# A change to a kernel

A Trainium2 kernel in Tile. Each change is traced through the code before it is run; then its result is given, and at the end why.

## The inputs

From the reference program:

~~~python
D_MODEL = 1024
BATCH = 1
SEQ = 512
DEPTH = 1
N_META = 16
GDN_HEADS = 8
GDN_DK = 128
GDN_DV = 128
CONV_WIDTH = 4
CHUNK = 64
ATT_HEADS = 8
ATT_KV_HEADS = 2
ATT_HD = 128
ATT_GROUP = ATT_HEADS // ATT_KV_HEADS
IDX_HEADS = 8
IDX_HD = 64
TOPK_MAX = 256
Q_BLOCK = 128
ROPE_THETA = 10000.0
D_FF = 4 * D_MODEL
EPS = 1e-6
GDN_QK_W = GDN_HEADS * GDN_DK
GDN_V_W = GDN_HEADS * GDN_DV
ATT_Q_W = ATT_HEADS * ATT_HD
ATT_KV_W = ATT_KV_HEADS * ATT_HD
SPLITS = (GDN_QK_W, GDN_QK_W, GDN_V_W, GDN_V_W, GDN_HEADS, GDN_HEADS,
          ATT_Q_W, ATT_KV_W, ATT_KV_W, IDX_HEADS * IDX_HD, IDX_HD, IDX_HEADS,
          D_MODEL, D_MODEL)
N_IN = sum(SPLITS)
kernel_name = "hybrid_gdn_dsa_gated_block"
_drawn_inputs = setup_inputs
def setup_inputs(seed: int = 0) -> dict:
    key = jax.random.key(seed)
    ks = jax.random.split(key, 20)
    f32 = jnp.float32
    def nrm(k, shape, scale):
        return jax.random.normal(k, shape, f32) * scale
    def gain(k, shape):
        return 1.0 + 0.02 * jax.random.normal(k, shape, f32)
    dt = jnp.exp(jax.random.uniform(ks[5], (DEPTH, GDN_HEADS), f32, math.log(1e-3), math.log(1e-1)))
    return {
        "x": jax.random.normal(ks[0], (BATCH, SEQ, D_MODEL), f32),
        "meta_tokens": nrm(ks[1], (N_META, D_MODEL), 1.0),
        "pre_mix_norm": gain(ks[2], (DEPTH, D_MODEL)),
        "w_in": nrm(ks[3], (DEPTH, D_MODEL, N_IN), D_MODEL ** -0.5),
        "conv_w": nrm(ks[4], (DEPTH, CONV_WIDTH, 2 * GDN_QK_W + GDN_V_W), CONV_WIDTH ** -0.5),
        "a_log": jnp.log(jax.random.uniform(ks[6], (DEPTH, GDN_HEADS), f32, 1.0, 16.0)),
        "dt_bias": jnp.log(jnp.expm1(dt)),
        "gdn_norm": gain(ks[7], (DEPTH, GDN_DV)),
        "w_branch_gdn": nrm(ks[8], (DEPTH, GDN_V_W, D_MODEL), GDN_V_W ** -0.5),
        "w_branch_dsa": nrm(ks[9], (DEPTH, ATT_Q_W, D_MODEL), ATT_Q_W ** -0.5),
        "w_out": nrm(ks[10], (DEPTH, D_MODEL, D_MODEL), D_MODEL ** -0.5),
        "post_mix_norm": gain(ks[11], (DEPTH, D_MODEL)),
        "pre_mlp_norm": gain(ks[12], (DEPTH, D_MODEL)),
        "w_up": nrm(ks[13], (DEPTH, D_MODEL, D_FF), D_MODEL ** -0.5),
        "w_down": nrm(ks[14], (DEPTH, D_FF, D_MODEL), D_FF ** -0.5),
        "post_mlp_norm": gain(ks[15], (DEPTH, D_MODEL)),
    }
def setup_inputs(seed=0):
    import zlib
    import numpy as np
    out = dict(_drawn_inputs(seed))
    spreads = {}
    factors = {'gdn_norm': 3.797, 'post_mix_norm': 3.79, 'pre_mlp_norm': 13.824, 'post_mlp_norm': 17.705}
    for name, (base, spread) in spreads.items():
        noise = np.random.default_rng([zlib.crc32(name.encode()), seed]).standard_normal(out[name].shape)
        drawn = base * np.exp(spread * noise) if base else spread * noise
        out[name] = __import__('jax').numpy.asarray(drawn.astype(out[name].dtype))
    for name, factor in factors.items():
        out[name] = (out[name] * factor).astype(out[name].dtype)
    return out
~~~

## The kernel

This version passes the check below. Parts that the changes do not touch are left out, as marked.

~~~python
import math
from contextlib import ExitStack
import numpy as np
import concourse.bass as bass
import concourse.tile as tile
from concourse import mybir
from concourse._compat import with_exitstack
F32 = mybir.dt.float32
F32R = mybir.dt.float32r
I32 = mybir.dt.int32
AF = mybir.ActivationFunctionType
ALU = mybir.AluOpType
AX = mybir.AxisListType
PSUM = bass.MemoryType.PSUM
DRAM = bass.MemoryType.DRAM
P = 128
D = 1024
KT = D // P
NM = 16
L = 512
T = NM + L
HT = T // 2
NH = 8
NT = L // P
DFF = 4096
EPS = 1e-6
BIG = 1e30
TOPK = 128
IDX_H = 8
IDX_D = 64
S4 = {"a": 4 * T, "b": 4 * L}
@with_exitstack
def hybrid_block(ctx: ExitStack, tc: tile.TileContext, io: dict, dbg=None):
    nc = tc.nc
    V, S, G, TE = nc.vector, nc.scalar, nc.gpsimd, nc.tensor
    def pool(name, bufs=1, stack=ctx, **kw):
        return stack.enter_context(tc.tile_pool(name=name, bufs=bufs, **kw))
    def f(ap):
        return ap.bitcast(F32)
    cst = pool("cst")
    wp = pool("wp")
    wk = pool("wk")
# ... lines 43 to 49 left out
    def ptile(name, p=None):
        return (p or pp).tile([P, 512], F32, tag="ps", name=name)
    def stile(name):
        return ptile(name, sp)
    def const(name, shape, dt=F32, tag=None):
        return cst.tile(shape, dt, tag=tag or name, name=name)
    ident = const("ident", [P, P])
    G.memset(ident, 0.0)
    G.affine_select(ident, ident, pattern=[[-1, P]], compare_op=ALU.not_equal, fill=1.0, base=0, channel_multiplier=1)
    tri1 = wk.tile([P, 2, P], F32, tag="tb", name="tri1", bufs=2)
    tri, ones = tri1[:, 0, :], tri1[:, 1, :]
    one = const("one", [P, 1])
    G.memset(one, 1.0)
    G.memset(ones, 1.0)
    G.affine_select(tri, ones, pattern=[[1, P]], compare_op=ALU.is_ge, fill=0.0, base=0, channel_multiplier=-1)
    gT = const("gT", [P, KT])
    nc.sync.dma_start(gT, io["preT"])
# ... lines 67 to 72 left out
    def wload(src, n, name):
        raw = wp.tile([P, 1024], F32, tag="raw", name=f"raw_{name}", bufs=2)
        nc.sync.dma_start(raw[:, :n], src)
        hi = wp.tile([P, 1024], F32R, tag="hl", name=f"hi_{name}", bufs=5)
        lo = wp.tile([P, 1024], F32R, tag="hl", name=f"lo_{name}", bufs=5)
        S.copy(hi[:, :n], raw[:, :n])
        V.tensor_tensor(lo[:, :n], raw[:, :n], f(hi[:, :n]), ALU.subtract)
        return hi, lo
    def rsqrt(out, a, shape, tag):
        p, n = shape
        y, t, h = (wk.tile([P, 40], F32, tag=f"rs_{x}", name=f"{x}_{tag}")[:p, :n] for x in "yth")
# ... lines 84 to 86 left out
        for it in range(3):
            if n == 1:
                V.scalar_tensor_tensor(t, y, y, h, ALU.mult, ALU.mult)
            else:
                V.tensor_tensor(t, y, y, ALU.mult)
                V.tensor_tensor(t, t, h, ALU.mult)
            V.scalar_tensor_tensor(out if it == 2 else y, t, 1.5, y, ALU.add, ALU.mult)
    def negabs(out, a):
        V.tensor_scalar(out.bitcast(I32), a.bitcast(I32), -(2**31), None, ALU.bitwise_or)
    def tokcols(t):
        return (0, NM) if t == 0 else (NM + (t - 1) * P, P)
    nhi = npool.tile([P, KT, T], F32R, name="nhi")
    nlo = npool.tile([P, KT, T], F32R, name="nlo")
    rb = const("rb", [P, T])
    sqs = wk.tile([P, T], F32, tag="ca", name="sqs", bufs=2)
    xr_ = slots.tile([P, KT, T], F32, tag="s1", name="xr")
    for k in range(KT):
# ... lines 104 to 107 left out
        sq = sqs if k == 0 else wk.tile([P, T], F32, tag="ca", name=f"xsq{k}", bufs=2)
        S.activation(sq, xr, AF.Square)
        S.activation(nhi[:, k, :], xr, AF.Copy, scale=gT[:, k : k + 1])
        V.scalar_tensor_tensor(nlo[:, k, :], xr, gT[:, k : k + 1], f(nhi[:, k, :]), ALU.mult, ALU.subtract)
        if k:
            V.tensor_tensor(sqs, sqs, sq, ALU.add)
    def token_scales():
        ssn = stile("ssn")
        rn_a = const("rn_a", [P, 5])
        rn = const("rn", [P, 5])
        V.memset(rn_a, 1.0)
        for t in range(5):
            c, n = tokcols(t)
            TE.matmul(ssn[:n, t : t + 1], sqs[:, c : c + n], one, start=True, stop=True)
        V.tensor_scalar(rn_a[:, 1:5], ssn[:, 1:5], 1.0 / D, EPS, ALU.mult, ALU.add)
        V.tensor_scalar(rn_a[:NM, 0:1], ssn[:NM, 0:1], 1.0 / D, EPS, ALU.mult, ALU.add)
        rsqrt(rn, rn_a, (P, 5), "n")
        def rows():
            pb, pc = stile("pb"), stile("pc")
            for t in range(5):
                c, n = tokcols(t)
                dg = wk.tile([P, P], F32, tag="cb", name=f"dg{t}", bufs=2)
                V.tensor_scalar(dg[:n, :n], ident[:n, :n], rn[:n, t : t + 1], None, ALU.mult)
                if t:
                    TE.matmul(pb[:, c - NM : c - NM + n], ones, dg, start=True, stop=True)
                else:
                    TE.matmul(pc[:, :n], ones[:n, :], dg[:n, :n], start=True, stop=True)
            S.copy(rb[:, :NM], pc[:, :NM])
            S.copy(rb[:, NM:], pb)
        return rn, rows
    def proj_a(w, name, moving=None, m=P, full=True):
        hi, lo = w
        mh, ml, base = moving if moving is not None else (nhi, nlo, 0 if full else NM)
        parts = [(ptile(f"pa_{name}_{i}"), c, HT) for i, c in enumerate((0, HT))] if full else [(ptile(f"pa_{name}"), 0, L)]
        for pt, c, n in parts:
            for k in range(KT):
                ws, ms = slice(k * m, (k + 1) * m), slice(base + c, base + c + n)
                TE.matmul(pt[:m, :n], hi[:, ws], mh[:, k, ms], start=(k == 0), stop=False)
                TE.matmul(pt[:m, :n], hi[:, ws], ml[:, k, ms], start=False, stop=False)
                TE.matmul(pt[:m, :n], lo[:, ws], mh[:, k, ms], start=False, stop=(k == KT - 1))
        return parts
    misc = const("misc", [96, T])
    G.memset(misc[64:96, :], 0.0)
    for pt, c, n in proj_a(w_misc, "misc", m=88):
        S.copy(misc[:88, c : c + n], pt[:88, :n])
    scp = stile("scp")
    for t in range(1, 5):
        c, n = tokcols(t)
# ... lines 156 to 164 left out
    def small(name, n=5):
        return const(name, [P, n, NH])
# ... lines 167 to 184 left out
    V.scalar_tensor_tensor(gg, gg, -1.0, ea.rearrange("p (o h) -> p o h", o=1).to_broadcast([P, 5, NH]), ALU.mult, ALU.mult)
    gcp = stile("gcp")
    g4 = gg[:, 1:5, :].rearrange("p a b -> p (a b)")
    TE.matmul(gcp[:, 8:40], tri, g4, start=True, stop=True)
    TE.matmul(gcp[:NM, 0:8], tri[:NM, :NM], gg[:NM, 0, :], start=True, stop=True)
    TE.matmul(gcp[:, 48:80], ones, g4, start=True, stop=True)
    TE.matmul(gcp[:NM, 40:48], ones[:NM, :NM], gg[:NM, 0, :], start=True, stop=True)
    gc, gl = small("gc"), small("gl")
    for dst, o in ((gc, 0), (gl, 40)):
# ... lines 194 to 196 left out
    egc, egl, kts = small("egc"), small("egl"), small("kts")
    S.activation(egc, gc, AF.Exp)
    S.activation(egl, gl, AF.Exp)
    V.tensor_tensor(kts, gl, gc, ALU.subtract)
    S.activation(kts, kts, AF.Exp)
    gtp = stile("gtp")
    TE.transpose(gtp[:32, 0:P], gc[:, 1:5, :].rearrange("p a b -> p (a b)"), ident)
    TE.transpose(gtp[:NH, P : P + NM], gc[:NM, 0, :], ident[:NM, :NM])
    gts = wk.tile([32, P + NM], F32, tag="cb", name="gts", bufs=2)
    V.tensor_copy(gts[:, 0:P], gtp[:32, 0:P])
    V.tensor_copy(gts[:NH, P : P + NM], gtp[:NH, P : P + NM])
    gcd = dr.tile([32, P], F32, name="gcd")
    gcdm = dr.tile([NH, NM], F32, name="gcdm")
    G.dma_start(gcd, gts[:, 0:P])
    G.dma_start(gcdm, gts[:NH, P : P + NM])
    egts = wk.tile([P, T], F32, tag="cb", name="egts", bufs=2)[:32, :P]
    last_exp = S.activation(egts, gts[:, 0:P], AF.Exp)
    egcd = dr.tile([32, P], F32, name="egcd")
    E = slots.tile([P, 32, P], F32, tag="s2", name="E")
    for h in range(NH):
        G.dma_start(E[:, 4 * h : 4 * h + 4, :], gcd.rearrange("(o j h) c -> h o j c", o=1, h=NH)[h].broadcast_to([P, NT, P]))
    G.dma_start(egcd, egts)
    zsp = cst.tile([P, 1024], F32, tag="st", name="zsp", bufs=2)[:NM]
    Em, Lmm = (zsp[:, o : o + P].rearrange("p (h s) -> p h s", s=NM) for o in (768, 896))
    G.dma_start(Em, gcdm.rearrange("(o a) b -> o a b", o=1).broadcast_to([NM, NH, NM]))
    ngc = small("ngc")
    V.tensor_scalar(ngc, gc, -1.0, None, ALU.mult)
    for h in range(NH):
        S.activation(Em[:, h, :], Em[:, h, :], AF.Abs, bias=ngc[:NM, 0, h : h + 1])
    def decay_abs(h):
        for i in range(4 * h, 4 * h + 4):
            S.activation(E[:, i, :], E[:, i, :], AF.Abs, bias=ngc[:, 1 + i % 4, h : h + 1])
    if dbg:
        dbg("misc", misc[:88]); dbg("gc", gc); dbg("beta", beta)
    silu = []
    def conv(g, c0, parts_of, out, name):
        cv = wk.tile([P, T], F32, tag="cv", name=f"cv_{name}", bufs=2)
        for pt, c, n in parts_of:
            S.copy(cv[:, c : c + n], pt[:, :n])
        V.tensor_tensor(cv, cv, rb, ALU.mult)
        y = wk.tile([P, T], F32, tag="y", name=f"cy_{name}", bufs=2)[:, : T - c0]
        S.activation(y, cv[:, c0:], AF.Copy, scale=convw[:, g, 3:4])
        for s in range(1, 4):
            o = max(c0, s)
            V.scalar_tensor_tensor(y[:, o - c0 :], cv[:, o - s : T - s], convw[:, g, 3 - s : 4 - s], y[:, o - c0 :], ALU.mult, ALU.add)
        with tc.issue_after(last_exp.ins):
            silu.append(S.activation(y if out is None else out, y, AF.Silu))
        return y
    kT = slots.tile([P, NH, T], F32, tag="s1", name="kT")
    ssk = const("ssk", [P, 2, 5, 4])
    G.memset(ssk[:, :, 0, :], 1.0)
    rk = const("rk", [P, 2, 5, 4])
    a1, a2, a3 = (small(x) for x in ("a1", "a2", "a3"))
    LD = 4 * (32 * P + 32)
    ld = [dr.tile([16, LD], F32, name=f"ld{x}") for x in range(2)]
    lam = slots.tile([P, 4096], F32, tag="s6", name="lam")
    lhs = slots.tile([P, 32, P], F32, tag="s3", name="lhs")
    lt = lam[:, 0:1024].rearrange("p (r s) -> p r s", s=32)
    XL = lam[:, 1024:3072].rearrange("p (i c) -> p i c", c=64)
    L1 = lam[:, 3072:4096].rearrange("p (i c) -> p i c", c=32)
    def keys(h):
        w = wload(io["w_k"][h], 1024, f"k{h}")
        sq = conv(8 + h, 0, proj_a(w, f"k{h}"), kT[:, h, :], f"k{h}")
        S.activation(sq, kT[:, h, :], AF.Square)
        ps = stile(f"kss{h}")
        for t in range(5):
            c, n = tokcols(t)
            TE.matmul(ps[:n, t : t + 1], sq[:, c : c + n], one, start=True, stop=True)
        x = h // 4
        S.copy(ssk[:, x, 1:5, h % 4], ps[:, 1:5])
        S.copy(ssk[:NM, x, 0, h % 4 : h % 4 + 1], ps[:NM, 0:1])
    def products(x):
        nonlocal last_exp
        h0 = 4 * x
        with tc.issue_after(silu[-1].ins):
            for h in range(h0, h0 + 4):
                e = E[:, 4 * h : 4 * h + 4, :]
                last_exp = S.activation(e, e, AF.Exp, scale=-1.0)
            if x == 0:
                last_exp = S.activation(Em, Em, AF.Exp, scale=-1.0)
        hh = slice(h0, h0 + 4)
        V.tensor_scalar(ssk[:, x], ssk[:, x], EPS, None, ALU.add)
        rsqrt(rk[:, x].rearrange("p a b -> p (a b)"), ssk[:, x].rearrange("p a b -> p (a b)"), (P, 20), f"k{x}")
        V.tensor_tensor(a2[:, :, hh], rk[:, x], beta[:, :, hh], ALU.mult)
        V.tensor_tensor(a1[:, :, hh], a2[:, :, hh], rk[:, x], ALU.mult)
        V.scalar_tensor_tensor(a3[:, :, hh], a1[:, :, hh], -1.0, egc[:, :, hh], ALU.mult, ALU.mult)
        for h in range(h0, h0 + 4):
            gp = stile(f"gp{h}")
            for j in range(NT):
                kt = kT[:, h, NM + j * P : NM + (j + 1) * P]
                TE.matmul(gp[:, j * P : (j + 1) * P], kt, kt, start=True, stop=True)
            for j in range(NT):
                V.scalar_tensor_tensor(lhs[:, 4 * h + j, :], gp[:, j * P : (j + 1) * P], a1[:, 1 + j, h : h + 1], E[:, 4 * h + j, :], ALU.mult, ALU.mult)
        ii = slice(16 * x, 16 * x + 16)
        G.dma_start(ld[x][:, : P * P].rearrange("i (c s) -> c i s", s=P), lhs[:, ii, :])
        for b in range(4):
            q = slice(64 * x + 16 * b, 64 * x + 16 * b + 16)
            G.dma_start(lt[q], ld[x].rearrange("i (b q) -> b i q", b=4)[b][:, : 32 * P].rearrange("i (r c) -> i r c", c=P)[:, :, 0:32])
        for q in range(2):
            r1, r2 = slice(64 * q, 64 * q + 32), slice(64 * q + 32, 64 * q + 64)
            G.tensor_copy(L1[r2, ii, :], lhs[r2, ii, r1])
        G.tensor_copy(XL[64:128, ii, :], lhs[64:128, ii, 0:64])
    for h in range(NH):
        keys(h)
        if h > 3:
            decay_abs(2 * h - 8)
            decay_abs(2 * h - 7)
        if h == 5:
            products(0)
    products(1)
    gpm = stile("gpm")
    for h in range(NH):
        TE.matmul(gpm[:NM, h * NM : (h + 1) * NM], kT[:, h, 0:NM], kT[:, h, 0:NM], start=True, stop=True)
    for h in range(NH):
        V.scalar_tensor_tensor(Lmm[:, h, :], gpm[:NM, h * NM : (h + 1) * NM], a1[:NM, 0, h : h + 1], Em[:, h, :], ALU.mult, ALU.mult)
    G.affine_select(E, E, pattern=[[0, 32], [1, P]], compare_op=ALU.is_ge, fill=0.0, base=0, channel_multiplier=-1)
    xd = dr.tile([2, 4, 16, 32, 32], F32, name="xd")
    yd = dr.tile([2, 4, 16, 32, 32], F32, name="yd")
    lm_ = dr.tile([NH, NM, NM], F32, name="lm_")
    ym_ = dr.tile([NH, NM, NM], F32, name="ym_")
    G.dma_start(lm_.rearrange("h r s -> r h s"), Lmm)
    def substitute(nlane, n, lt, x, tmp):
        G.memset(x, 0.0)
        G.memset(x.rearrange("p a b -> p (a b)")[:, 0 : n * n : n + 1], 1.0)
        for s in range(n - 1):
            a, b = n - 1 - s, s + 1
            tv = tmp[:, : a * b].rearrange("p (a b) -> p a b", b=b)
            V.tensor_tensor(tv, lt[:, s + 1 :, s : s + 1].to_broadcast([nlane, a, b]), x[:, s : s + 1, :b].to_broadcast([nlane, a, b]), ALU.mult)
            V.tensor_tensor(x[:, s + 1 :, :b], x[:, s + 1 :, :b], tv, ALU.subtract)
            yield
        V.tensor_copy(tmp.rearrange("p (a b) -> p a b", b=n), x.rearrange("p a b -> p b a"))
    Ym = const("Ym", [NM, NH, NM])
    Y = [slots.tile([P, S4[x]], F32, tag=f"s4{x}", name=f"Y{x}")[:, :2048].rearrange("p (i c) -> p i c", c=P) for x in "ab"]
    def inverse():
        lx, ltmp = (wk.tile([P, 1024], F32, tag="tb", name=f"sub{x}", bufs=2) for x in range(2))
        xl = lx.rearrange("p (a b) -> p a b", b=32)
        for x in range(2):
            G.memset(Y[x], 0.0)
        G.memset(XL[0:32, :, 32:64], 0.0)
        yield from substitute(P, 32, lt, xl, ltmp)
        for x in range(2):
            lanes = slice(64 * x, 64 * x + 64)
            G.dma_start(yd[x].rearrange("b i r s -> (b i) (r s)"), ltmp[lanes])
            G.dma_start(xd[x].rearrange("b i r s -> (b i) (r s)"), lx[lanes])
        for x in range(2):
            ii = slice(16 * x, 16 * x + 16)
            for b in range(4):
                r = slice(32 * b, 32 * b + 32)
                G.dma_start(Y[x][r, :, r], yd[x, b].rearrange("i s c -> s i c"))
                if b < 3:
                    G.dma_start((XL[r, ii, r] if b < 2 else L1[r, ii]), xd[x, b].rearrange("i r s -> r i s"))
        yield
        zl, zx = (zsp[:NH, o : o + 256].rearrange("p (a b) -> p a b", b=NM) for o in (0, 256))
        G.dma_start(zl, lm_)
        zt = zsp[:NH, 512:768]
        yield from substitute(NH, NM, zl, zx, zt)
        G.dma_start(ym_.rearrange("h s c -> h (s c)"), zt)
        G.dma_start(Ym, ym_.rearrange("h s c -> s h c"))
    inv = inverse()
    def advance(n):
        for _ in range(n):
            next(inv, None)
    vb = slots.tile([P, 32, P], F32, tag="s5", name="vb")
    vbm = cst.tile([NM, NH, P], F32, tag="st", name="vbm", bufs=2)
    for h in range(NH):
        w = wload(io["w_v"][h], 1024, f"v{h}")
        vT = conv(16 + h, 0, proj_a(w, f"v{h}"), None, f"v{h}")
        advance(3)
        ps, pm = stile(f"vtp{h}"), stile(f"vtm{h}")
        for j in range(NT):
            TE.transpose(ps[:, j * P : (j + 1) * P], vT[:, NM + j * P : NM + (j + 1) * P], ident)
        TE.transpose(pm[:NM, 0:P], vT[:, 0:NM], ident)
        for j in range(NT):
            S.mul(vb[:, 4 * h + j, :], ps[:, j * P : (j + 1) * P], a2[:, 1 + j, h : h + 1])
        S.mul(vbm[:, h, :], pm[:NM, 0:P], a2[:NM, 0, h : h + 1])
    qT = slots.tile([P, NH, L], F32, tag="s3", name="qT")
    ssq = const("ssq", [P, NT, NH])
    for h in range(NH):
        w = wload(io["w_q"][h], 1024, f"q{h}")
        q = qT[:, h, :]
        sq = conv(h, NM, proj_a(w, f"q{h}"), q, f"q{h}")
        S.activation(sq, q, AF.Square)
        ps = stile(f"qss{h}")
        for j in range(NT):
            TE.matmul(ps[:, j : j + 1], sq[:, j * P : (j + 1) * P], one, start=True, stop=True)
        S.copy(ssq[:, :, h], ps[:, 0:NT])
        pa = stile(f"qk{h}")
        for j in range(NT):
            c = j * P
            TE.matmul(pa[:, c : c + P], kT[:, h, NM + c : NM + c + P], q[:, c : c + P], start=True, stop=True)
        e = E[:, 4 * h : 4 * h + 4, :]
        V.tensor_tensor(e, pa.rearrange("p (j c) -> p j c", c=P), e, ALU.mult)
        ex = wk.tile([P, L], F32, tag="cc", name=f"qex{h}", bufs=2)
        G.dma_start(ex.rearrange("p (j c) -> p j c", c=P), egcd.rearrange("(o j h) c -> h o j c", o=1, h=NH)[h].broadcast_to([P, NT, P]))
        V.tensor_tensor(q, q, ex, ALU.mult)
        advance(4)
    rq, rqq = small("rq", NT), small("rqq", NT)
    advance(60)
    V.tensor_scalar(ssq, ssq, EPS, None, ALU.add)
    rsqrt(rq.rearrange("p a b -> p (a b)"), ssq.rearrange("p a b -> p (a b)"), (P, 32), "q")
    V.tensor_scalar(rq, rq, float(P) ** -0.5, None, ALU.mult)
    V.scalar_tensor_tensor(rqq, rq, 1.0 / P, rq, ALU.mult, ALU.mult)
    Mt = wk.tile([P, 1024], F32, tag="tb", name="Mt", bufs=2)
    for half in range(2):
        pm, py = stile(f"pm{half}"), stile(f"py{half}")
        for q in range(2):
            r1, r2 = slice(64 * q, 64 * q + 32), slice(64 * q + 32, 64 * q + 64)
            for i in range(16):
                e = half * 16 + i
                TE.matmul(pm[r1, 32 * i : 32 * i + 32], L1[r2, e, :], Y[half][r2, i, r2], start=True, stop=True)
        for q in range(2):
            r1 = slice(64 * q, 64 * q + 32)
            S.copy(Mt[r1, half * 512 : half * 512 + 512], pm[r1, :])
        for q in range(2):
            r1 = slice(64 * q, 64 * q + 32)
            for i in range(16):
                e = half * 16 + i
                TE.matmul(py[r1, 32 * i : 32 * i + 32], (L1 if q else XL)[r1, e, 0:32], Mt[r1, 32 * e : 32 * e + 32], start=True, stop=True)
        for q in range(2):
            r1, r2 = slice(64 * q, 64 * q + 32), slice(64 * q + 32, 64 * q + 64)
            S.mul(Y[half][r1, :, r2], py[r1, :].rearrange("p (a b) -> p a b", b=32), -1.0)
        V.transpose(XL[32:64, half * 16 : half * 16 + 16, 0:32], Y[half][0:32, :, 32:64])
    for qd in range(4):
        pm, py = stile(f"pm2{qd}"), stile(f"py2{qd}")
        M2 = wk.tile([64, 512], F32, tag="tb", name=f"M2{qd}", bufs=2)
        for i in range(8):
            e = qd * 8 + i
            TE.matmul(pm[:64, 64 * i : 64 * i + 64], XL[64:128, e, :], Y[e // 16][64:128, e % 16, 64:128], start=True, stop=True)
        S.copy(M2[:, :512], pm[:64, :])
        for i in range(8):
            e = qd * 8 + i
            TE.matmul(py[:64, 64 * i : 64 * i + 64], XL[0:64, e, :], M2[:, 64 * i : 64 * i + 64], start=True, stop=True)
        S.mul(Y[qd // 2][0:64, qd % 2 * 8 : qd % 2 * 8 + 8, 64:128], py[:64, :].rearrange("p (a b) -> p a b", b=64), -1.0)
    if dbg:
        pass
    def proj_b(src, name, lhs, evac, tiles=range(NT)):
        ws = [wload(src[c], 1024, f"{name}{c}") for c in range(2)]
        for t in tiles:
            pt = ptile(f"pb_{name}{t}")[:, :256]
            for k in range(KT):
                lh, ll = lhs(k, t)
                whi, wlo = (a[:, (k % 4) * 256 : (k % 4) * 256 + 256] for a in ws[k // 4])
                TE.matmul(pt, lh, whi, start=(k == 0), stop=False)
                TE.matmul(pt, lh, wlo, start=False, stop=False)
                TE.matmul(pt, ll, whi, start=False, stop=(k == KT - 1))
            evac(pt, t)
    gnh = const("gnh", [P, P])
    G.dma_start(gnh, io["gdn_norm"].broadcast_to([P, P]))
    zn = slots.tile([P, NT, D], F32, tag="s6", name="zn")
    for hf in range(4):
        def z_evac(pt, t, hf=hf):
            zg = wk.tile([P, T], F32, tag="y", name=f"zg{hf}{t}", bufs=2)[:, :256]
            S.activation(zg, pt, AF.Silu, scale=rn[:, 1 + t : 2 + t])
            V.tensor_tensor(
                zn[:, t, hf * 256 : hf * 256 + 256].rearrange("p (a b) -> p a b", b=P), zg.rearrange("p (a b) -> p a b", b=P),
                gnh.rearrange("p (o b) -> p o b", o=1).to_broadcast([P, 2, P]), ALU.mult,
            )
        proj_b(io["w_z"][hf], f"z{hf}", lambda k, t: (nhi[:, k, NM + t * P : NM + (t + 1) * P], nlo[:, k, NM + t * P : NM + (t + 1) * P]), z_evac)
    def ktok(cols, n, col, h0, name):
        ps = stile(f"ktp{name}")
        for i in range(4):
            TE.transpose(ps[:n, i * P : (i + 1) * P], kT[:, h0 + i, cols], ident)
        kt = wk.tile([P, 512], F32, tag="cc", name=f"kt{name}", bufs=2)[:n].rearrange("p (a b) -> p a b", b=P)
        V.tensor_tensor(kt, ps[:n].rearrange("p (a b) -> p a b", b=P), kts[:n, col, h0 : h0 + 4].rearrange("p (a o) -> p a o", o=1).to_broadcast([n, 4, P]), ALU.mult)
        return kt
    def hs(i):
        return slice(i * P, (i + 1) * P)
    def recurrence():
        st = cst.tile([P, NH, P], F32, tag="st", name="st_m", bufs=2)
        grp = (0, 4)
        kt = [ktok(slice(0, NM), NM, 0, h0, f"m{h0}") for h0 in grp]
        for a, h0 in enumerate(grp):
            pw, pu = stile(f"pwm{h0}"), stile(f"pum{h0}")
            for i in range(4):
                TE.matmul(pw[:NM, hs(i)], Ym[:, h0 + i, :], vbm[:, h0 + i, :], start=True, stop=True)
            wsb = wk.tile([P, 512], F32, tag="cb", name=f"wm{h0}", bufs=2)[:NM]
            S.copy(wsb, pw[:NM, :])
            for i in range(4):
                TE.matmul(pu[:, hs(i)], kt[a][:, i, :], wsb[:, hs(i)], start=True, stop=True)
            S.copy(st[:, h0 : h0 + 4, :].rearrange("p a b -> p (a b)"), pu)
        for j in range(NT):
            last = j == NT - 1
            c = slice(NM + j * P, NM + (j + 1) * P)
            st2 = None if last else cst.tile([P, NH, P], F32, tag="st", name=f"st_{j}", bufs=2)
            sso = wk.tile([P, NH], F32, tag="sso", name=f"sso{j}", bufs=2)
            osb = wk.tile([P, NH, P], F32, tag="tb", name=f"osb{j}", bufs=2)
            pk, R, pw, wsb, kt = {}, {}, {}, {}, {}
            for h0 in grp:
                pk[h0] = stile(f"pk{j}{h0}")
                for i in range(4):
                    TE.matmul(pk[h0][:, hs(i)], kT[:, h0 + i, c], st[:, h0 + i, :], start=True, stop=True)
            for h0 in grp:
                R[h0] = wk.tile([P, 512], F32, tag="ca", name=f"R{j}{h0}", bufs=2)
# ... lines 490 to 492 left out
            for h0 in grp:
                pw[h0] = stile(f"pw{j}{h0}")
                for i in range(4):
                    TE.matmul(pw[h0][:, hs(i)], Y[h0 // 4][:, 4 * i + j, :], R[h0][:, hs(i)], start=True, stop=True)
                wsb[h0] = wk.tile([P, 512], F32, tag="cb", name=f"w{j}{h0}", bufs=2)
                S.copy(wsb[h0], pw[h0])
            if not last:
                kt = [ktok(c, P, 1 + j, h0, f"{j}{h0}") for h0 in grp]
                for a, h0 in enumerate(grp):
                    pu = stile(f"pu{j}{h0}")
                    for i in range(4):
                        TE.matmul(pu[:, hs(i)], kt[a][:, i, :], wsb[h0][:, hs(i)], start=True, stop=True)
                    for i in range(4):
                        h = h0 + i
                        V.scalar_tensor_tensor(st2[:, h, :], st[:, h, :], egl[:, 1 + j, h : h + 1], pu[:, hs(i)], ALU.mult, ALU.add)
            for h0 in grp:
                po = stile(f"po{j}{h0}")
                for i in range(4):
                    h = h0 + i
                    mm = TE.matmul(po[:, hs(i)], qT[:, h, j * P : (j + 1) * P], st[:, h, :], start=True, stop=False)
                    if i:
                        tc.keep_in_program_order(mm)
                    TE.matmul(po[:, hs(i)], E[:, 4 * h + j, :], wsb[h0][:, hs(i)], start=False, stop=True)
                S.copy(osb[:, h0 : h0 + 4, :].rearrange("p a b -> p (a b)"), po)
                sq = R[h0]
                S.activation(sq, po, AF.Square)
                V.tensor_reduce(sso[:, h0 : h0 + 4], sq.rearrange("p (a b) -> p a b", b=P), AX.X, ALU.add)
            st = st2
            V.tensor_tensor(sso, sso, rqq[:, j, :], ALU.mult)
            V.tensor_scalar(sso, sso, EPS, None, ALU.add)
            ro = wk.tile([P, NH], F32, tag="ro", name=f"ro{j}", bufs=2)
# ... lines 524 to 532 left out
    def split(hi, lo, src):
        S.copy(hi, src)
        V.tensor_tensor(lo, src, f(hi), ALU.subtract)
    yhi = slots.tile([P, NH, L], F32R, tag="s1", name="yhi")
    ylo = slots.tile([P, NH, L], F32R, tag="s2", name="ylo")
    for h in range(NH):
        ps = stile(f"yt{h}")
        for j in range(NT):
            TE.transpose(ps[:, j * P : (j + 1) * P], zn[:, j, h * P : (h + 1) * P], ident)
        split(yhi[:, h, :], ylo[:, h, :], ps)
    def rope_tables(name):
        tb = wk.tile([P, 2, T], F32, tag="tb", name=f"tb_{name}", bufs=2)
        nc.sync.dma_start(tb, io[name])
        for i in range(2):
            V.tensor_tensor(tb[:, i, :], tb[:, i, :], rb, ALU.mult)
        return tb
    def rope(parts, tb, half, base, out, name, np_=P):
        for pt, c, n in parts:
            u = wk.tile([P, T], F32, tag="y", name=f"ru_{name}{c}", bufs=2)
            b = base + c
            for s in range(0, np_, half):
                d = s ^ half
                S.copy(u[d : d + half, :n], pt[s : s + half, :n])
            V.tensor_tensor(u[:np_, :n], u[:np_, :n], tb[:np_, 1, b : b + n], ALU.mult)
            o = out[:np_, c : c + n]
            V.tensor_tensor(o, pt[:np_, :n], tb[:np_, 0, b : b + n], ALU.mult)
            V.tensor_tensor(o, o, u[:np_, :n], ALU.add)
    tbi = rope_tables("rope_i")
    ik = cst.tile([P, 2, T], F32R, tag="st", name="ik", bufs=2)
    ikr = wk.tile([P, T], F32, tag="cv", name="ikr", bufs=2)
# ... lines 563 to 567 left out
    iq = slots.tile([P, 2, 4, L], F32R, tag="s3", name="iq")
    for m in range(4):
        w = wload(io["w_iq"][m], 1024, f"iq{m}")
        r = wk.tile([P, T], F32, tag="cv", name=f"iqr{m}", bufs=2)[:, :L]
        rope(proj_a(w, f"iq{m}", full=False), tbi, 32, NM, r, f"iq{m}")
        split(iq[:, 0, m, :], iq[:, 1, m, :], r)
    wi = small("wi", NT)
# ... lines 575 to 577 left out
    ak = slots.tile([P, S4["a"]], F32R, tag="s4a", name="ak").rearrange("p (x g t) -> p x g t", x=2, g=2)
    mask = slots.tile([P, S4["b"]], F32, tag="s4b", name="mask")[:, : sum(nks)]
    for i in range(NT):
        nk = nks[i]
        parts = [(0, nk)] if nk <= 512 else [(0, nk // 2), (nk // 2, nk // 2)]
        acc = mask[:, offs[i] : offs[i] + nk]
        for h in range(IDX_H):
# ... lines 585 to 587 left out
            r = wk.tile([P, T], F32, tag="ca", name=f"ir{i}{h}", bufs=2)[:, :nk]
            for o, n in parts:
                ps = stile(f"is{i}{h}{o}")
                TE.matmul(ps[:, :n], iq[rows, 0, m, qs], ik[rows, 0, o : o + n], start=True, stop=False)
                TE.matmul(ps[:, :n], iq[rows, 0, m, qs], ik[rows, 1, o : o + n], start=False, stop=False)
                TE.matmul(ps[:, :n], iq[rows, 1, m, qs], ik[rows, 0, o : o + n], start=False, stop=True)
                S.activation(r[:, o : o + n], ps[:, :n], AF.Relu)
            if h == 0:
                V.tensor_scalar(acc, r, wi[:, i, 0:1], None, ALU.mult)
            else:
                V.scalar_tensor_tensor(acc, r, wi[:, i, h : h + 1], acc, ALU.mult, ALU.add)
        if dbg:
            dbg(f"acc{i}", acc)
        tail = acc[:, nk - P : nk]
        G.affine_select(tail, tail, pattern=[[-1, P]], compare_op=ALU.is_ge, fill=-BIG, base=0, channel_multiplier=1)
    def gate(wname, m, out):
        w = wload(io[wname][m], 1024, f"{wname}{m}")
        ((pt, _, _),) = proj_a(w, f"{wname}{m}", full=False)
        V.tensor_tensor(out, pt, rb[:, NM:], ALU.mult)
        S.activation(out, out, AF.Tanh, scale=0.5)
    mg = slots.tile([P, KT, L], F32, tag="s5", name="mg")
    for m in range(KT):
        sg = wk.tile([P, T], F32, tag="cv", name=f"sga{m}", bufs=2)[:, :L]
        gate("w_ga", m, sg)
        w = wload(io["w_bg"][m], 1024, f"bg{m}")
        ((pt, _, _),) = proj_a(w, f"bg{m}", moving=(yhi, ylo, 0), full=False)
        V.scalar_tensor_tensor(mg[:, m, :], sg, 1.0, pt, ALU.add, ALU.mult)
    if dbg:
        dbg("mg", mg)
    tba = rope_tables("rope_a")
    av = [cst.tile([P, 5, 256], F32R, tag="st", name=f"av{x}", bufs=2) for x in range(2)]
    for g in range(2):
        w = wload(io["w_ak"][g], 1024, f"ak{g}")
        r = wk.tile([P, T], F32, tag="cv", name=f"akr{g}", bufs=2)
        rope(proj_a(w, f"ak{g}"), tba, 64, 0, r, f"ak{g}")
        split(ak[:, 0, g, :], ak[:, 1, g, :], r)
    for g in range(2):
        w = wload(io["w_av"][g], 1024, f"av{g}")
        vT = wk.tile([P, T], F32, tag="cv", name=f"avT{g}", bufs=2)
        for pt, c, n in proj_a(w, f"av{g}"):
            V.tensor_tensor(vT[:, c : c + n], pt[:, :n], rb[:, c : c + n], ALU.mult)
        ps, pm = stile(f"avp{g}"), stile(f"avm{g}")
        for t in range(4):
            TE.transpose(ps[:, t * P : (t + 1) * P], vT[:, t * P : (t + 1) * P], ident)
# ... lines 632 to 636 left out
    def queries(g):
        a = slots.tile([P, 2, 4, L], F32R, tag=("s6", "s3")[g], name=f"aq{g}")
        aq.append(a)
        for r_ in range(4):
            w = wload(io["w_aq"][4 * g + r_], 1024, f"aq{g}{r_}")
            r = wk.tile([P, T], F32, tag="cv", name=f"aqr{g}{r_}", bufs=2)[:, :L]
            rope(proj_a(w, f"aq{g}{r_}", full=False), tba, 64, NM, r, f"aq{g}{r_}")
            split(a[:, 0, r_, :], a[:, 1, r_, :], r)
    queries(0)
    for i in range(NT):
        nk = nks[i]
        mk = mask[:, offs[i] : offs[i] + nk]
        m8 = wk.tile([P, 8], F32, tag="m8", name=f"m8{i}", bufs=2)
        if i == 0:
            rev = wk.tile([P, 512], F32, tag="cc", name="rev", bufs=2)[:, :nk]
# ... lines 652 to 656 left out
            head = rev[:, 0:P]
            G.affine_select(head, head, pattern=[[1, P]], compare_op=ALU.is_ge, fill=-BIG, base=1 - P, channel_multiplier=1)
            V.tensor_copy(mk, rev[:, ::-1])
        else:
            for _ in range(TOPK // 8):
                V.max(m8, mk)
# ... lines 663 to 666 left out
    lms = slots.tile([P, 2, 4, T], F32, tag="s1", name="lms")
    scale = float(P) ** -0.5
    def softmax(g, i):
        nk = nks[i]
        parts = [(0, nk)] if nk <= 512 else [(0, nk // 2), (nk // 2, nk // 2)]
        qs = slice(i * P, (i + 1) * P)
        a = aq[g]
        lm = lms[:, i % 2, :, :nk]
        mx = wk.tile([P, 3, 4], F32, tag="mx", name=f"mx{i}{g}", bufs=2)
        for r_ in range(4):
            init = -3.0e38
            for pi, (o, n) in enumerate(parts):
                ps = stile(f"as{i}{g}{r_}{o}")
                TE.matmul(ps[:, :n], a[:, 0, r_, qs], ak[:, 0, g, o : o + n], start=True, stop=False)
                TE.matmul(ps[:, :n], a[:, 0, r_, qs], ak[:, 1, g, o : o + n], start=False, stop=False)
                TE.matmul(ps[:, :n], a[:, 1, r_, qs], ak[:, 0, g, o : o + n], start=False, stop=True)
                m_ = mx[:, pi, r_ : r_ + 1]
                V.tensor_tensor_reduce(
# ... lines 685 to 688 left out
        nm, sm, rs = (wk.tile([P, 4], F32, tag=x, name=f"{x}{i}{g}", bufs=2) for x in ("nm", "sm", "rs"))
# ... lines 690 to 696 left out
    def values(g, i, lm):
        a, nk = aq[g], nks[i]
        qs = slice(i * P, (i + 1) * P)
        po = stile(f"ao{i}{g}")
        ntile = -(-nk // P)
        for t in range(ntile):
            n = min(P, nk - t * P)
            ps = stile(f"apt{i}{g}{t}")
            for r_ in range(4):
                TE.transpose(ps[:n, r_ * P : (r_ + 1) * P], lm[:, r_, t * P : t * P + n], ident)
            ph = wk.tile([P, 512], F32R, tag="ca", name=f"ph{i}{g}{t}", bufs=2)
            pl = wk.tile([P, 512], F32R, tag="cb", name=f"pl{i}{g}{t}", bufs=2)
            split(ph[:n], pl[:n], ps[:n])
            vh, vl = (av[x][:n, t, g * P : (g + 1) * P] for x in range(2))
            TE.matmul(po, vh, ph[:n], start=(t == 0), stop=False)
            TE.matmul(po, vh, pl[:n], start=False, stop=False)
            TE.matmul(po, vl, ph[:n], start=False, stop=(t == ntile - 1))
        split(a[:, 0, :, qs], a[:, 1, :, qs], po.rearrange("p (a b) -> p a b", b=P))
    pend = None
# ... lines 716 to 724 left out
    sgb = slots.tile([P, KT, L], F32, tag="s2", name="sgb")
# ... lines 726 to 733 left out
    mhi = slots.tile([P, KT, L], F32R, tag="s1", name="mhi")
    mlo_ = [slots.tile([P, S4[x]], F32R, tag=f"s4{x}", name=f"mlo{x}")[:, :2048].rearrange("p (k t) -> p k t", t=L) for x in "ab"]
    mlo = [mlo_[k // 4][:, k % 4, :] for k in range(KT)]
    for m in range(KT):
# ... lines 738 to 740 left out
        for k in range(KT):
            oh, ol = (aq[k // 4][:, x, k % 4, :] for x in range(2))
            ws = slice(k * P, (k + 1) * P)
            TE.matmul(pt, hi[:, ws], oh, start=(k == 0), stop=False)
            TE.matmul(pt, hi[:, ws], ol, start=False, stop=False)
            TE.matmul(pt, lo[:, ws], oh, start=False, stop=(k == KT - 1))
        tm = wk.tile([P, T], F32, tag="y", name=f"tm{m}", bufs=2)[:, :L]
        V.scalar_tensor_tensor(tm, sgb[:, m, :], 1.0, pt, ALU.add, ALU.mult)
        V.tensor_tensor(tm, tm, mg[:, m, :], ALU.add)
        split(mhi[:, m, :], mlo[m], tm)
    h2 = slots.tile([P, NT, D], F32, tag="s3", name="h2")
    n2h = mp.tile([P, KT, L], F32R, name="n2h")
    n2l = mp.tile([P, KT, L], F32R, name="n2l")
    gx = slots.tile([P, 4, D], F32, tag="s5", name="gx")
# ... lines 755 to 757 left out
    xs = slots.tile([P, NT, D], F32, tag="s6", name="xs")
    nc.sync.dma_start(xs, io["x"].rearrange("(t p) d -> p t d", p=P))
    ss2 = const("ss2", [P, NT, 4])
    def rms(out, a, t, sc_, name):
        v = wk.tile([P, 1], F32, tag="rv", name=f"rv_{name}", bufs=2)
        if a.shape[-1] > 1:
            V.reduce_sum(v, a, axis=AX.X)
            a = v
        V.tensor_scalar(v, a, sc_, EPS, ALU.mult, ALU.add)
        rsqrt(out, v, (P, 1), name)
    def mix_done(t):
        r1 = wk.tile([P, 1], F32, tag="r1", name=f"r1{t}", bufs=2)
# ... lines 770 to 774 left out
        s1 = wk.tile([P, 1], F32, tag="s1", name=f"s1{t}", bufs=2)
        S.activation(n2, h, AF.Square, accum_out=s1)
        r2 = wk.tile([P, 1], F32, tag="r2", name=f"r2{t}", bufs=2)
        rms(r2, s1, t, 1.0 / D, f"n2{t}")
        V.scalar_tensor_tensor(n2, h, r2, gmlp, ALU.mult, ALU.mult)
        for b in range(2):
            ps = stile(f"n2t{t}{b}")
            for k in range(4):
                TE.transpose(ps[:, k * P : (k + 1) * P], n2[:, (4 * b + k) * P : (4 * b + k + 1) * P], ident)
            ts = slice(t * P, (t + 1) * P)
            split(n2h[:, 4 * b : 4 * b + 4, ts], n2l[:, 4 * b : 4 * b + 4, ts], ps.rearrange("p (a b) -> p a b", b=P))
    for n in range(8):
        half, hf = n // 4, n % 4
        def o_evac(pt, t, hf=hf):
            cs = slice(hf * 256, hf * 256 + 256)
            V.tensor_tensor(h2[:, t, cs], pt, gpost[:, cs], ALU.mult)
            jk = wk.tile([P, T], F32, tag="ca", name=f"jk{hf}{t}", bufs=2)[:, :256]
            S.activation(jk, pt, AF.Square, accum_out=ss2[:, t, hf : hf + 1])
            if hf == 3:
                mix_done(t)
# ... lines 795 to 800 left out
    gfin = wk.tile([P, D], F32, tag="tb", name="gfin", bufs=2)
    G.dma_start(gfin, io["post_mlp_norm"].broadcast_to([P, D]))
    acc_ = [slots.tile([P, S4[x]], F32, tag=f"s4{x}", name=f"macc{x}")[:, :2048].rearrange("p (t d) -> p t d", d=D) for x in "ab"]
    acc = [acc_[t // 2][:, t % 2, :] for t in range(NT)]
    ss3 = const("ss3", [P, NT, 4])
    NG = DFF // 1024
    us = {}
    def up_tile(g, i, c0, n):
        uh, ul = us[g]
        nm = f"up{g}{i}{c0}"
        hi, lo = wload(io["w_up"][8 * g + i], 1024, nm)
        pt = ptile(nm)[:, :n]
        ms = slice(c0, c0 + n)
        for k in range(KT):
            ws = slice(k * P, (k + 1) * P)
            TE.matmul(pt, hi[:, ws], n2h[:, k, ms], start=(k == 0), stop=False)
            TE.matmul(pt, hi[:, ws], n2l[:, k, ms], start=False, stop=False)
            TE.matmul(pt, lo[:, ws], n2h[:, k, ms], start=False, stop=(k == KT - 1))
        r = wk.tile([P, T], F32, tag="cv", name=f"r{nm}", bufs=2)[:, :n]
        S.activation(r, pt, AF.Relu)
        u = wk.tile([P, T], F32, tag="y", name=f"u{nm}", bufs=2)[:, :n]
        V.tensor_tensor(u, r, r, ALU.mult)
        split(uh[:, i, ms], ul[:, i, ms], u)
    def up(g):
        uh = slots.tile([P, 8, L], F32R, tag=("s2", "s6")[g % 2], name=f"uh{g}")
        ul = slots.tile([P, 8, L], F32R, tag=("s1", "s5")[g % 2], name=f"ul{g}")
        us[g] = (uh, ul)
        first = 4 if g == 0 else 0
        for c0 in (0, 256):
            for i in range(first):
                up_tile(g, i, c0, 256)
        for i in range(first, 8):
            up_tile(g, i, 0, L)
    def down(g):
        uh, ul = us[g]
        last = g == NG - 1
        def d_evac(pt, t, hf):
            cs = slice(hf * 256, hf * 256 + 256)
            a = acc[t][:, cs]
            if g == 0:
                S.copy(a, pt)
            else:
                V.tensor_tensor(a, a, pt, ALU.add)
            if not last:
                return
            jk = wk.tile([P, T], F32, tag="ca", name=f"jd{hf}{t}", bufs=2)[:, :256]
            S.activation(jk, a, AF.Square, accum_out=ss3[:, t, hf : hf + 1])
            V.tensor_tensor(a, a, gfin[:, cs], ALU.mult)
            if hf == 3:
                r3 = wk.tile([P, 1], F32, tag="r1", name=f"r3{t}", bufs=2)
                rms(r3, ss3[:, t, :], t, 1.0 / D, f"fin{t}")
                for x in (slice(0, 512), slice(512, 1024)):
                    o = acc[t][:, x]
                    V.scalar_tensor_tensor(o, o, r3, h2[:, t, x], ALU.mult, ALU.add)
                    nc.sync.dma_start(io["out"][t * P : (t + 1) * P, x], o)
        for tiles in ((0, 1), (2, 3)) if last else (range(NT),):
            for hf in range(4):
                proj_b(
# ... lines 859 to 869 left out
def layout(x, meta_tokens, pre_mix_norm, w_in, conv_w, a_log, dt_bias, gdn_norm, w_branch_gdn, w_branch_dsa, w_out,
           post_mix_norm, pre_mlp_norm, w_up, w_down, post_mlp_norm):
    def cols(w, c0, n, width=P):
        k = w.shape[0] // P
        a = np.asarray(w)[:, c0 : c0 + n * width].reshape(k, P, n, width)
        return a.transpose(2, 1, 0, 3).reshape(n, P, k * width)
    w = np.asarray(w_in)[0]
# ... lines 877 to 886 left out
    def rows(w):
        a = np.asarray(w).reshape(-1, 2, 4, P, 4, 256)
        return a.transpose(0, 4, 1, 3, 2, 5).reshape(-1, 4, 2, P, 1024)
    def table(dim):
        e = (-(np.arange(0, dim, 2, dtype=np.float32)) / np.float32(dim)).astype(np.float64)
        inv = (10000.0**e).astype(np.float32)
        ang = np.arange(T, dtype=np.float32)[None, :] * inv[:, None]
        c, s = np.cos(ang), np.sin(ang)
        r = P // dim
        return np.stack([np.tile(np.concatenate([c, c]), (r, 1)), np.tile(np.concatenate([-s, s]), (r, 1))], axis=1).astype(np.float32)
# ... lines 897 to 906 left out
OUT = "out"
def kernel(**inputs):
    import concourse.bacc as bacc
    from concourse.bass_utils import run_bass_kernel_spmd
    arrays = layout(**inputs)
    nc = bacc.Bacc("TRN2", target_bir_lowering=False, num_devices=1)
    io = {k: nc.dram_tensor(k, a.shape, mybir.dt.from_np(a.dtype), kind="ExternalInput").ap() for k, a in arrays.items()}
    io[OUT] = nc.dram_tensor(OUT, (L, D), F32, kind="ExternalOutput").ap()
    with tile.TileContext(nc) as tc:
        hybrid_block(tc, io)
    r = run_bass_kernel_spmd(nc, [arrays], core_ids=[0])
    return r.results[0][OUT].reshape(1, L, D)
~~~

## The check

Each version is built for the chip and then run in the instruction-level simulator with its race detector on. The run must end, and the outputs must be finite and agree with the reference within bounds. A version can fail by a data race, a semaphore race, a deadlock, NaN or inf, wrong values, a read of memory that it has not written, or a refusal by the build. The simulator fills memory that was never written with NaN and refuses most reads of bytes that still belong to an earlier tile. Tile gives a tile its slot at its first write; tiles of one tag take their slots in the order in which the code first writes them, while other ready work may be reordered; a deadlock over slots is found when the kernel is built.

## Change 1, to the kernel above

~~~diff
--- before.py
+++ after.py
@@ -229,12 +229,16 @@
     if dbg:
         dbg("misc", misc[:88]); dbg("gc", gc); dbg("beta", beta)
     silu = []
-    def conv(g, c0, parts_of, out, name):
-        cv = wk.tile([P, T], F32, tag="cv", name=f"cv_{name}", bufs=2)
+    def conv(g, c0, parts_of, out, name, wide=False):
+        if wide:
+            both = wk.tile([P, 2, T], F32, tag="tb", name=f"cb_{name}", bufs=2)
+            cv, y = both[:, 0, :], both[:, 1, : T - c0]
+        else:
+            cv = wk.tile([P, T], F32, tag="cv", name=f"cv_{name}", bufs=2)
+            y = wk.tile([P, T], F32, tag="y", name=f"cy_{name}", bufs=2)[:, : T - c0]
         for pt, c, n in parts_of:
             S.copy(cv[:, c : c + n], pt[:, :n])
         V.tensor_tensor(cv, cv, rb, ALU.mult)
-        y = wk.tile([P, T], F32, tag="y", name=f"cy_{name}", bufs=2)[:, : T - c0]
         S.activation(y, cv[:, c0:], AF.Copy, scale=convw[:, g, 3:4])
         for s in range(1, 4):
             o = max(c0, s)
@@ -256,7 +260,7 @@
     L1 = lam[:, 3072:4096].rearrange("p (i c) -> p i c", c=32)
     def keys(h):
         w = wload(io["w_k"][h], 1024, f"k{h}")
-        sq = conv(8 + h, 0, proj_a(w, f"k{h}"), kT[:, h, :], f"k{h}")
+        sq = conv(8 + h, 0, proj_a(w, f"k{h}"), kT[:, h, :], f"k{h}", wide=h % 4 > 1)
         S.activation(sq, kT[:, h, :], AF.Square)
         ps = stile(f"kss{h}")
         for t in range(5):
@@ -301,15 +305,12 @@
         if h > 3:
             decay_abs(2 * h - 8)
             decay_abs(2 * h - 7)
-        if h == 5:
-            products(0)
-    products(1)
+    products(0)
     gpm = stile("gpm")
     for h in range(NH):
         TE.matmul(gpm[:NM, h * NM : (h + 1) * NM], kT[:, h, 0:NM], kT[:, h, 0:NM], start=True, stop=True)
     for h in range(NH):
         V.scalar_tensor_tensor(Lmm[:, h, :], gpm[:NM, h * NM : (h + 1) * NM], a1[:NM, 0, h : h + 1], Em[:, h, :], ALU.mult, ALU.mult)
-    G.affine_select(E, E, pattern=[[0, 32], [1, P]], compare_op=ALU.is_ge, fill=0.0, base=0, channel_multiplier=-1)
     xd = dr.tile([2, 4, 16, 32, 32], F32, name="xd")
     yd = dr.tile([2, 4, 16, 32, 32], F32, name="yd")
     lm_ = dr.tile([NH, NM, NM], F32, name="lm_")
@@ -361,6 +362,9 @@
     for h in range(NH):
         w = wload(io["w_v"][h], 1024, f"v{h}")
         vT = conv(16 + h, 0, proj_a(w, f"v{h}"), None, f"v{h}")
+        if h == 0:
+            products(1)
+            G.affine_select(E, E, pattern=[[0, 32], [1, P]], compare_op=ALU.is_ge, fill=0.0, base=0, channel_multiplier=-1)
         advance(3)
         ps, pm = stile(f"vtp{h}"), stile(f"vtm{h}")
         for j in range(NT):
~~~

### Trace

1. The diff, hunk by hunk.
   - `conv` gains `wide`. When set, `cv` and `y` are the two halves of one `[P, 2, T]` tile of tag `tb` (bufs=2); otherwise tags `cv` and `y` are used as before. The `y` allocation moves ahead of the copies.
   - `keys` passes `wide=h % 4 > 1`, that is h = 2, 3, 6, 7.
   - `products(0)` moves from inside the key loop (h == 5) to after it. `products(1)` leaves that place. The `affine_select` over `E` leaves the stretch after `Lmm`.
   - `products(1)` and the `affine_select` now run in the value loop at h == 0, after `conv` of v0 and before `advance(3)`.

2. Size of tag `tb`. The wide tile is 2*528*4 = 4224 bytes per partition. `rope_tables` already takes `[P, 2, T]` from this tag, so its slot maximum is already 4224 bytes. SBUF use does not grow.

3. Can the wide tiles deadlock on the two `tb` slots? First writes in code order are `tri1`, `cb_k2`, `cb_k3`, `cb_k6`, `cb_k7`, then `lx` and `ltmp` from `inverse`. `tri` and `ones` have their last printed use in the `gcp` matmuls and in `rows`. `conv` reads `rb`, which `rows` fills through `ones`. The call of `rows` is in left-out lines, so its place is not visible, though h = 0 and 1 already need `rb` before any wide tile. `cb_k6` needs only the release of `cb_k2`, whose last reader is the `kss2` matmul group. `lx` and `ltmp` need `cb_k6` and `cb_k7`, whose readers depend on nothing inside `inverse`. No cycle appears.

4. Bytes inside a wide tile. `cv = both[:, 0, :]` is columns 0..527, and `y = both[:, 1, :528]` is columns 528..1055. For s=1, `y[:, 1:]` reads `cv[:, 0:527]`; for s=3, `y[:, 3:]` reads `cv[:, 0:525]`. The halves are disjoint. The copies fill 0..263 and 264..527 of `cv`, so everything read there is written. All operands in the wide tile are fp32 SBUF starting at partition 0, which VectorE and ScalarE accept.

5. `products(0)` after the loop. It needs `E` for heads 0..3 after the `Abs` step: h = 4 calls `decay_abs(0)` and `decay_abs(1)`, and h = 5 calls 2 and 3. `ssk[:, 0]` is complete after h = 3. Its `issue_after(silu[-1].ins)` now names the Silu of k7, which is traced earlier. The Silus of k6 and k7 are now tied to the `egts` Exp, also earlier. These edges run forward.

6. `products(1)` at v0. Heads 4..7 of `E` are ready after h = 6 (4, 5) and h = 7 (6, 7). `silu[-1]` is v0's Silu, itself tied to the Exp of `Em` in `products(0)`. The v1 Silu is then tied to the last Exp of `products(1)`. The chain is acyclic. The tile `cy_v0` stays live across `products(1)`, which takes no `y` slot.

7. Does `substitute` still find `lt` complete? `products(0)` fills lanes 0..63 and `products(1)` lanes 64..127, both traced before `advance(3)` first enters `inverse`. `XL` and `L1` for items 16..31 are also copied before the matmuls over them. The `affine_select` on `E` still follows every `lhs` product and precedes the `qk` multiply in the query loop. These placements hold.

8. What did the old `products(1)` supply to the lines between its old and new places? Among those lines is the `gpm` block:
   `V.scalar_tensor_tensor(Lmm[:, h, :], gpm[:NM, h * NM : (h + 1) * NM], a1[:NM, 0, h : h + 1], Em[:, h, :], ALU.mult, ALU.mult)` for h in 0..7.
   `gpm` reads only `kT`, written for all eight heads. `Em` had its Exp for all eight heads in `products(0)`, under `x == 0`. That leaves `a1`.

9. Who writes `a1`? `a1, a2, a3 = (small(x) for x in ("a1", "a2", "a3"))` only allocates `[P, 5, 8]` tiles, each with its own tag in `cst`, and no memset follows. The one printed writer is `V.tensor_tensor(a1[:, :, hh], a2[:, :, hh], rk[:, x], ALU.mult)` in `products`, with `hh = slice(4 * x, 4 * x + 4)`. With x = 0 it writes heads 0..3. Every line between the allocation and the `gpm` block that could name `a1` is printed, and the earlier left-out lines come before the name exists.

10. By hand over the `Lmm` loop. At h = 0, `a1[:16, 0, 0:1]` was written by `products(0)`. At h = 3, `a1[:16, 0, 3:4]` was too. At h = 4, the read is `a1[:16, 0, 4:5]`, and its only writer is `products(1)`, now traced later in the value loop. The same holds to h = 7.

11. Could the scheduler put that write first? Dependencies follow traced accesses: the read at h = 4 comes first, so the later write becomes write-after-read and must wait for it. Tile's tracking preserves the wrong order. The `a1` tile already has its slot from the heads 0..3 write, so allocation is no obstacle, and the missing bytes of that slot are simply unwritten.

12. Consequence. Columns 4..7 of `a1` are fill when VectorE takes them as the pointer scalar. `Lmm[:, 4:8, :]` would go to `lm_`, then `zl`, the 16-wide substitution, `Ym`, and the meta state of heads 4..7. NaN downstream would follow if the same read were let through.

13. Other readers of late values: `a2` for v0 is read in `S.mul(vb...)` after `products(1)`, and `a3` is used only later. `rk[:, 1]` is read only inside `products(1)`. The meta block is the only broken reader found.

14. Weighing. The `tb` reuse, the activation ordering edges and the moved mask close. The unwritten read of `a1[:16, 0, 4:8]` happens on every schedule and precedes any NaN in an output. The forecast is a failure by a read of never-written memory, with NaN on the way as its alternative appearance.

Verdict before the run: it reads memory that it has not written, or goes out of bounds (chance of passing: 3 in 100).

### Result

The version read memory that it had not written, or went out of bounds.

~~~text
RuntimeError: Attempt to read data for sbuf tensor a1_349 (id: 59) accessed memory that's uninitialized
~~~

## Trying a fix

Step 10 found it: the message names `a1_349`, the tile `a1`, whose heads 4..7 are unwritten when `Lmm` reads them at h = 4. The repair keeps the late `products(1)` and traces the whole `gpm` block and its `lm_` store after it.

~~~diff
--- before.py
+++ after.py
@@ -307,14 +307,15 @@
             decay_abs(2 * h - 7)
     products(0)
-    gpm = stile("gpm")
-    for h in range(NH):
-        TE.matmul(gpm[:NM, h * NM : (h + 1) * NM], kT[:, h, 0:NM], kT[:, h, 0:NM], start=True, stop=True)
-    for h in range(NH):
-        V.scalar_tensor_tensor(Lmm[:, h, :], gpm[:NM, h * NM : (h + 1) * NM], a1[:NM, 0, h : h + 1], Em[:, h, :], ALU.mult, ALU.mult)
+    def meta_products():
+        gpm = stile("gpm")
+        for h in range(NH):
+            TE.matmul(gpm[:NM, h * NM : (h + 1) * NM], kT[:, h, 0:NM], kT[:, h, 0:NM], start=True, stop=True)
+        for h in range(NH):
+            V.scalar_tensor_tensor(Lmm[:, h, :], gpm[:NM, h * NM : (h + 1) * NM], a1[:NM, 0, h : h + 1], Em[:, h, :], ALU.mult, ALU.mult)
+        G.dma_start(lm_.rearrange("h r s -> r h s"), Lmm)
     xd = dr.tile([2, 4, 16, 32, 32], F32, name="xd")
     yd = dr.tile([2, 4, 16, 32, 32], F32, name="yd")
     lm_ = dr.tile([NH, NM, NM], F32, name="lm_")
     ym_ = dr.tile([NH, NM, NM], F32, name="ym_")
-    G.dma_start(lm_.rearrange("h r s -> r h s"), Lmm)
     def substitute(nlane, n, lt, x, tmp):
         G.memset(x, 0.0)
@@ -366,4 +367,5 @@
             products(1)
             G.affine_select(E, E, pattern=[[0, 32], [1, P]], compare_op=ALU.is_ge, fill=0.0, base=0, channel_multiplier=-1)
+            meta_products()
         advance(3)
         ps, pm = stile(f"vtp{h}"), stile(f"vtm{h}")
~~~

Both halves of `a1` are written before the first `Lmm` read. The `lm_` store is traced before `advance(3)` enters `inverse`, so before `zl` loads it. `Lmm` stays in `zsp`, and `vbm` takes the second `st` slot only later. The helper's own `h` leaves the value loop's `h` alone, and `gpm` is drained at once. The remaining risk is a second fault around the moved activations or the wide tiles, which looks small. Chance of passing: 88 in 100.

The patched version passed the check.

The run confirms that the moved block and store cure the fault in the simulator; the patched version was not run on a chip. The late `products(1)`, the wide tiles and the moved mask all stay. Given up is the early place of the `gpm` matmuls and of the `Lmm` products of heads 0 to 3. Those could stay after `products(0)`, with only heads 4 to 7 and the store moved; that variant was not run.

## Why change 1 failed

Tile orders accesses as they are traced, so a write traced after a read waits behind it and cannot feed it. A reader of all eight heads must therefore be traced after both calls that fill them. Before the change both calls of `products` stood ahead of the `gpm` block.

A chip would be harmed: it would multiply by whatever bytes the slot held, spoiling the 16-token meta blocks of heads 4 to 7 (not run).

The trace in hindsight. The forecast was right, and for the real cause. Steps 8 to 10 decided it, and step 11 rightly ruled out a rescue by the scheduler. Step 3 left the place of the `rows` call open because its lines are left out. The patched version keeps the wide `tb` tiles and passed, so that doubt and the ordering edges of steps 5 and 6 are settled for the build and the simulator. The path from the unwritten read to NaN in step 12 was not run.

To carry over. When a call that fills part of a shared tile is moved later, list the readers between its old and new places and run each reader's loop over the indices that this call writes.
